# A change to a kernel

A Trainium2 kernel in raw Bass. Each change is traced through the code before it is run; then its result is given, and at the end why.

## The inputs

From the reference program:

~~~python
D_MODEL = 1024
BATCH = 1
SEQ = 256
DEPTH = 2
N_MIXERS = 2
N_SSM_LAYERS = (DEPTH + 1) // 2
N_ATTN_LAYERS = DEPTH // 2
SSM_WIDTH = D_MODEL
SSM_GROUP = 16
SSM_GROUPS = SSM_WIDTH // SSM_GROUP
SSM_STATE = 64
DT_MIN = 1e-3
DT_MAX = 1e-1
HEAD_DIM = 128
N_HEADS = D_MODEL // HEAD_DIM
ATTN_WIDTH = N_HEADS * HEAD_DIM
ROT_DIM = HEAD_DIM // 4
ROPE_THETA = 500000.0
MOBA_BLOCK = 256
MOBA_TOPK = 3
Q_CHUNK = 128
NORM_EPS = 1e-6
MLA_HEADS = 8
MLA_NOPE = 64
MLA_ROPE = 32
MLA_V = 64
MLA_Q_RANK = 256
MLA_KV_RANK = 128
Q_BLOCK = 128
CONV_CH = 512
CONV_WIDTH = 31
RET_HEADS = 4
RET_DK = 128
RET_DV = 256
RET_CHUNK = 128
FFN_HIDDEN = -(-8 * D_MODEL // (3 * 256)) * 256
N_BRANCH = 3
ROPE_BASE = 10000.0
EPS = 1e-6
IN_SPLITS = (MLA_Q_RANK, MLA_KV_RANK, MLA_ROPE, 2 * CONV_CH,
             RET_HEADS * RET_DK, RET_HEADS * RET_DK, RET_HEADS * RET_DV, RET_HEADS * RET_DV,
             N_BRANCH * D_MODEL)
_drawn_inputs = setup_inputs
def setup_inputs(seed=0):
    out = dict(first_inputs(seed))
    for name, value in second_inputs(seed + 1).items():
        if name != "x":
            out[name + "_2"] = value
    return out
def setup_inputs(seed=0):
    import zlib
    import numpy as np
    out = dict(_drawn_inputs(seed))
    spreads = {}
    factors = {'norm_g': 3.538,
     'ssm_a_re': 43.493,
     'ssm_b_glu': 8.0,
     'attn_q_gain': 8.0,
     'attn_k_gain': 8.0,
     'ln_ffn_post_2': 16.783,
     'mla_q_norm_2': 21.819,
     'mla_kv_norm_2': 8.0,
     'conv_ln_g_2': 22.512,
     'conv_ln_b_2': 23.856,
     'ret_gn_g_2': 27.552,
     'ln_mix_post_2': 8.0,
     'ln_ffn_pre_2': 3.658,
     'conv_b_dw_2': 8.0,
     'ret_decay_logits_2': 29.72}
    for name, (base, spread) in spreads.items():
        noise = np.random.default_rng([zlib.crc32(name.encode()), seed]).standard_normal(out[name].shape)
        drawn = base * np.exp(spread * noise) if base else spread * noise
        out[name] = __import__('jax').numpy.asarray(drawn.astype(out[name].dtype))
    for name, factor in factors.items():
        out[name] = (out[name] * factor).astype(out[name].dtype)
    return out
~~~

## The kernel

This version passes the check below. Parts that the changes do not touch are left out, as marked.

~~~python
import math
from contextlib import ExitStack
import numpy as np
import concourse.bass as bass
from concourse import mybir
F32 = mybir.dt.float32
F32R = mybir.dt.float32r
I32 = mybir.dt.int32
ALU = mybir.AluOpType
ACT = mybir.ActivationFunctionType
AX = mybir.AxisListType.X
P = 128
SEQ = 256
TT = SEQ // P
D = 1024
DT = D // P
# ... lines 17 to 19 left out
NSUB = SEQ // SUB
Q = GROUPS // 2
PARTS = 4
PQ = Q // PARTS
PCOLS = D // PARTS
JB = P // NSUB
GB = GROUPS // PARTS // JB
HEADS, HD = 8, 128
ROT = HD // 4
# ... lines 29 to 32 left out
CONV, TAPS = 512, 31
# ... lines 34 to 38 left out
R = 4
SLOT = 1024
def weight_plan():
    chunks = []
    def add(name, n, width, ktiles):
        slots = [(k, min(2, ktiles - k)) for k in range(0, ktiles, 2)]
# ... lines 45 to 86 left out
NORMS = ["hn", "h1"] + [f"L{l}.{n}" for l in range(DEPTH2) for n in ("h", "h2")]
# ... lines 88 to 114 left out
def build(nc, stream, consts, x_in, ssm_ab, ssm_ldt, ssm_bc, rows, qk_gain, positions, decay, conv_p, lat_gain, out):
# ... lines 116 to 120 left out
    with ctx:
# ... lines 122 to 125 left out
        raw = sb("weights_raw", [P, R, SLOT])
        w_hi = sb("weights_hi", [P, R, SLOT], F32R)
        w_lo = sb("weights_lo", [P, R, SLOT], F32R)
# ... lines 129 to 131 left out
        hT = sb("h_T", [P, TT, D])
# ... lines 133 to 142 left out
        with ExitStack() as s0:
            f0_hi = sb("hn_F_hi", [P, DT, SEQ], F32R, s0)
            f0_lo = sb("hn_F_lo", [P, DT, SEQ], F32R, s0)
        with ExitStack() as s0:
            mm = sb("toeplitz", [P, 2, SUB, PCOLS], F32, s0)
        f_hi = sb("act_F_hi", [P, DT, SEQ], F32R)
        f_lo = sb("act_F_lo", [P, DT, SEQ], F32R)
        with ExitStack() as s1:
# ... lines 151 to 158 left out
            turn = sb("turns", [P, 2, Q, NSUB], F32, s1)
# ... lines 160 to 175 left out
            yT = hT
        with ExitStack() as s2:
# ... lines 178 to 181 left out
            qkg = sb("qk_gain", [P, 2, HD], F32, s2)
            sq = sb("squares", [P, TT, 512], F32, s2)
            ropt = sb("rope_tmp", [P, TT, 4, 64], F32, s2)
            a_qk = sb("a_qk_F", [P, 2, 512], F32, s2)
            a_s = sb("a_scores", [P, 2, TT, SEQ], F32, s2)
            a_p = sb("a_probs", [P, 2, TT, SEQ], F32, s2)
            a_pt = sb("a_probs_T", [P, 2, TT, TT, P], F32, s2)
            a_st = sb("a_stat", [P, 2, 8], F32, s2)
# ... lines 190 to 224 left out
        rv = hT
# ... lines 226 to 229 left out
        raw_in = [sem(f"weights_in{i}") for i in range(R)]
# ... lines 231 to 235 left out
        turned_lo = sem("turned_lo_made")
# ... lines 237 to 271 left out
        gelu_made = sem("gelu_made")
# ... lines 273 to 349 left out
        mix_at, turn_at = {}, {}
# ... lines 351 to 380 left out
        GAINS = [("norm0", rows_normed, 2), ("d_skip", gelu_made, 4), ("b_glu", glu_biased, 4),
# ... lines 382 to 394 left out
        def splitter(make):
            state = [0]
            def upto(n):
                while state[0] < min(n, NS):
                    make(state[0])
                    state[0] += 1
            return upto
# ... lines 402 to 407 left out
        def _(pe):
# ... lines 409 to 411 left out
            def f_tiles(chunk):
# ... lines 413 to 418 left out
                if ".conv_o." in chunk:
                    return f_hi, f_lo, 4
                return (f0_hi, f0_lo, 0) if chunk.startswith("ssm_in") else (f_hi, f_lo, 0)
            def run(n):
                nonlocal pos
                for _ in range(n):
                    s = slots[pos]
                    c = table[s["chunk"]]
                    par, w = c["index"] % 2, s["width"]
                    hi, lo, k0 = f_tiles(s["chunk"])
                    first, last = pos == c["first"], pos == c["first"] + c["n"] - 1
                    pe.wait_ge(lo_made, pos + 1)
                    for t in range(TT):
                        if first and acc_user[par]:
                            who, value = reader_of(acc_user[par], t)
                            pe.wait_ge(who, value)
                        for kk in range(s["nk"]):
                            k = k0 + s["k"] + kk
                            wh = w_hi[:, pos % R, kk * w:(kk + 1) * w]
                            wl = w_lo[:, pos % R, kk * w:(kk + 1) * w]
                            xh, xl = (f[:, k, t * P:(t + 1) * P] for f in (hi, lo))
                            o = acc[par][t][:, 0:w]
                            pe.matmul(o, xh, wh, start=first and kk == 0, stop=False)
                            pe.matmul(o, xl, wh, start=False, stop=False)
                            i = pe.matmul(o, xh, wl, start=False, stop=last and kk == s["nk"] - 1)
                    i.then_inc(slot_used, 1)
                    acc_user[par] = s["chunk"]
                    pos += 1
            def mix(name, who, value):
                n = len(mix_at)
                mix_at[name] = (n, pos)
                if mix_user[n % 2]:
# ... lines 451 to 458 stand in the diff
                        pe.wait_ge(turned_lo, n - 1)
                    for t in range(TT):
                        who, value = ready(t, k)
                        pe.wait_ge(who, value)
# ... lines 463 to 474 stand in the diff
                return lambda t, k: tensor[:, t, k * P:(k + 1) * P]
            pe.wait_ge(consts_in, 16)
            turn("hn", DT, tiles_of(hT), lambda t, k: (rows_normed, t + 1), True)
            run(12)
            def taps_and_turned_b(qd):
                pe.wait_ge(b_mats_made, qd + 1)
                pe.wait_ge(c_paired, 2 * (qd + 1))
                b = mix(f"ssm{qd}.taps", taps_out, qd + 1)
# ... lines 483 to 538 left out
                                          stop=(c == 1), skip_group_check=True)
                            if q == PQ - 1 and c == 1:
                                i.then_inc(y_ready, 1)
            taps_and_turned_b(0)
            state_terms(0)
            for qd in range(PARTS):
                if qd + 1 < PARTS:
                    taps_and_turned_b(qd + 1)
# ... lines 547 to 558 stand in the diff
                    n = min(per_gap, spare)
                    run(n)
                    spare -= n
                for i in range(n_heads + 1):
                    h, done = i - 1, base + i
                    if i < n_heads:
                        b = mix(f"{tag}.qk{i}", qk_copied, done + 1)
                        for n, src in enumerate((src_q, src_k)):
                            for t in range(TT):
                                x = pe.transpose(b[0:dk, (2 * n + t) * P:(2 * n + t + 1) * P], src(t, i), ident)
                        x.then_inc(mixed, 1)
                    fill_gap()
                    if i > 0:
                        pe.wait_ge(probs_made, 2 * done)
                        b = mix(f"{tag}.pt{h}", probs_T_copied, done)
                        for qt in range(TT):
                            for kt in range(TT):
                                x = pe.transpose(b[:, (2 * qt + kt) * P:(2 * qt + kt + 1) * P],
                                                 probs[:, h % 2, qt, kt * P:(kt + 1) * P], ident)
                        x.then_inc(mixed, 1)
                    if i < n_heads:
                        pe.wait_ge(qk_copied, done + 1)
                        b = mix(f"{tag}.s{i}", *((scores_masked, done + 1) if masked else (probs_made, 2 * done + 2)))
                        for qt in range(TT):
                            x = pe.matmul(b[:, qt * SEQ:(qt + 1) * SEQ], qk[0:dk, i % 2, qt * P:(qt + 1) * P],
                                          qk[0:dk, i % 2, SEQ:2 * SEQ], start=True, stop=True)
                        x.then_inc(mixed, 1)
                    fill_gap()
                    if i > 0:
                        pe.wait_ge(probs_T_copied, done)
                        pe.wait_ge(v_copied if masked else mla_v_copied, v_ready(h))
                        b = mix(f"{tag}.o{h}", outs_scaled, 2 * done)
                        for qt in range(TT):
                            for kt in range(TT):
                                x = pe.matmul(b[:, qt * dv:(qt + 1) * dv], probs_t[:, h % 2, qt, kt, :],
                                              src_v(kt, h), start=(kt == 0), stop=(kt == TT - 1))
                        x.then_inc(mixed, 1)
# ... lines 596 to 602 stand in the diff
                turn(f"L{l}.h", DT, tiles_of(hT), lambda t, k: (rows_normed, 4 + 4 * l + t + 1), True)
                run(8)
                turn(f"L{l}.lat", 3, tiles_of(cnT), lambda t, k: (lat_rows, 2 * l + t + 1))
                split_made()
                run(12)
                pe.wait_ge(conv_glu_rows, TT * (l + 1))
                for n in range(2):
                    b = mix(f"L{l}.cin{n}", conv_in, 2 * l + n + 1)
# ... lines 611 to 617 left out
                heads(f"L{l}.mla", MLA_H, MQK, MV, lambda t, h: mq[:, t, h, :], lambda t, h: mk[:, t, h, :],
                      lambda t, h: mv[:, t, h, :], m_qk, m_p, m_pt, HEADS + MLA_H * l, False,
                      lambda h: 4 * (l + 1), 36, 2)
                pe.wait_ge(ret_roped, 2 * TT * (l + 1))
                for h in range(RH):
                    b = mix(f"L{l}.rqk{h}", ret_qk_copied, RH * l + h + 1)
                    for n, src in enumerate((rqT, rkT)):
                        for t in range(TT):
                            x = pe.transpose(b[:, (2 * n + t) * P:(2 * n + t + 1) * P], src[:, t, h * RDK:(h + 1) * RDK], ident)
# ... lines 627 to 645 left out
                turn(f"L{l}.mo", 4, lambda t, k: mo[:, t, 2 * k:2 * k + 2, :].rearrange("p h d -> p (h d)"),
                     lambda t, k: (outs_scaled, 2 * (HEADS + MLA_H * (l + 1))))
# ... lines 648 to 665 left out
                turn(f"L{l}.ro", DT, tiles_of(hT), lambda t, k: (ret_rows, 2 * l + t + 1), True)
                run(4)
                turn(f"L{l}.merged", DT, lambda t, k: gat[:, 0, t, k * P:(k + 1) * P], lambda t, k: (merged, 4 * l + 2 * (k // 4) + t + 1), True)
                run(4)
                turn(f"L{l}.h2", DT, tiles_of(hT), lambda t, k: (rows_normed, 6 + 4 * l + t + 1), True)
                for c in range(HT // 2 + 1):
                    if 0 < c < HT // 2:
                        run(4)
                    if c > 0:
                        turn(f"L{l}.hid{c - 1}", 2, lambda t, k: fh[:, (c - 1) % 2, t, k * P:(k + 1) * P],
# ... lines 676 to 681 left out
        def _(sp):
# ... lines 683 to 698 left out
            def y_to_rows(qd):
# ... lines 700 to 706 left out
                for t in range(TT):
                    sp.dma_start(yT[:, t, cols], y_scr[t * P:(t + 1) * P, cols]).then_inc(y_in, 16)
# ... lines 709 to 714 left out
            for s, d in enumerate(slots):
                n = d["nk"] * d["width"]
                if s >= R:
                    sp.wait_ge(lo_made, s - R + 1)
                src = stream[d["off"]:d["off"] + P * n].rearrange("(p n) -> p n", p=P)
                sp.dma_start(raw[:, s % R, 0:n], src).then_inc(raw_in[s % R], 16)
# ... lines 721 to 723 left out
                if s == 18:
                    toeplitz(0)
                    for qd in range(PARTS):
                        if qd + 1 < PARTS:
                            toeplitz(qd + 1)
                        if qd + 2 < PARTS:
# ... lines 730 to 735 left out
        def _(act):
            pos = 0
            def make_hi(s):
                n = slots[s]["nk"] * slots[s]["width"]
                act.wait_ge(raw_in[s % R], 16 * (s // R + 1))
                if s >= R:
                    act.wait_ge(slot_used, s - R + 1)
                act.activation(w_hi[:, s % R, 0:n], raw[:, s % R, 0:n], ACT.Copy).then_inc(hi_made, 1)
            splits = splitter(make_hi)
            def take(name):
                n, p = mix_at[name]
                splits(p + R - 1)
                act.wait_ge(mixed, n + 1)
                return mx[n % 2]
            def run(n):
                nonlocal pos
                for name, end in chunks_ending(pos, pos + n):
# ... lines 753 to 760 stand in the diff
                    nk = min(2, ktiles - k)
                    act.activation(dst[:, k0 + k:k0 + k + nk, :], tp[n % 2][:, 0:nk * SEQ].rearrange("p (k t) -> p k t", t=SEQ),
                                   ACT.Copy, scale=scale).then_inc(turned_hi, 1)
            last_squares = None
            def squares(src, total, done, value):
                nonlocal last_squares
                if last_squares:
                    act.wait_ge(last_squares[0], last_squares[1])
                act.activation(junk[:, 0:src.shape[1]], src, ACT.Square, accum_out=total).then_inc(done, 1)
                last_squares = (done, value)
            def square_sums(name, ready, value, each=1):
                a = stats_of(name, 4)
                for t in range(TT):
                    act.wait_ge(ready, value + t * each)
                    squares(xT[:, t, :], a[:, t:t + 1], norm_sums, 2 * NORMS.index(name) + t + 1)
            def evac(name):
# ... lines 777 to 782 left out
                if kind == "glu." and name[0] != "L":
                    for t in range(TT):
                        act.wait_ge(glu_biased, 2 * i + t + 1)
                        part = junk[:, 512 * t:512 * (t + 1)]
                        act.activation(part, part, ACT.Tanh, scale=0.5).then_inc(glu_tanh, 1)
                    return
                for t, b in enumerate(banks_of(act, name)):
# ... lines 790 to 794 left out
                    elif kind == "ssm_in.":
                        act.activation(zT[:, t, odd], b, ACT.Tanh, scale=0.5).then_inc(z_tanh, 1)
# ... lines 797 to 803 left out
                    elif kind == "attn_in.":
                        act.activation(szT[:, t, odd], b, ACT.Tanh, scale=0.5).then_inc(attn_z_tanh, 1)
# ... lines 806 to 813 left out
                    elif kind == "glu.":
                        act.activation(gt[:, t, :], b, ACT.Tanh, scale=0.5).then_inc(read, 1)
# ... lines 816 to 823 left out
                    elif kind == "ret.":
                        act.activation(rg[:, t, odd], b, ACT.Tanh, scale=0.5).then_inc(ret_g_tanh, 1)
                    elif kind == "gate.":
                        act.activation(gat[:, i // 2, t, odd], b, ACT.Tanh, scale=0.5).then_inc(read, 1)
                    elif kind in ("out.", "down."):
                        a = stats_of(f"L{l}.{kind}post", 8)
                        squares(b, a[:, 2 * t + i:2 * t + i + 1], post_sums,
                                8 * l + (kind == "down.") * 4 + 2 * i + t + 1)
                    elif kind == "ffn.":
                        n = HT * l + 2 * i + t
                        if n >= 4:
# ... lines 835 to 840 stand in the diff
            act.activation(par[:, 2, :], par[:, 0, :], ACT.Exp).then_inc(ssm_mag, 1)
# ... lines 842 to 849 stand in the diff
                    act.wait_ge(mixed, mix_at[f"ssm{qd - 1}.taps"][0] + 1)
                for e in range(2):
                    rowsel = slice(64 * e, 64 * e + 64)
                    for c in range(2):
                        x = act.activation(cp2[rowsel, c, :, e, :], bc[rowsel, 2 + c, :, PQ * qd:PQ * (qd + 1)].rearrange("p c q -> p q c"), ACT.Copy)
                    x.then_inc(c_paired, 1)
            def taps_and_turned_b(qd):
                b = take(f"ssm{qd}.taps")
# ... lines 858 to 869 left out
                if qd + 1 < PARTS:
# ... lines 871 to 881 left out
            def gelu_tanh(qd):
                act.wait_ge(gelu_in, qd + 1)
                act.activation(gw[:, :, :], gw[:, :, :], ACT.Tanh, scale=math.sqrt(2.0 / math.pi)).then_inc(gelu_tanh_made, 1)
# ... lines 885 to 891 left out
                    act.wait_ge(y_ready, 2 * qd - 2)
                act.activation(ug[:, qd % 2, :, :], b[:, :].rearrange("p (g k) -> p g k", k=P), ACT.Copy).then_inc(u_groups_copied, 1)
            act.wait_ge(c_pairs_zero, 1)
            act.wait_ge(c_negated, 1)
            pair_c(0)
            taps_and_turned_b(0)
            u_groups(0)
            for qd in range(PARTS):
# ... lines 900 to 916 stand in the diff
                    n = min(per_gap, spare)
                    run(n)
                    spare -= n
                for i in range(n_heads + 1):
                    if i < n_heads:
                        b = take(f"{tag}.qk{i}")
                        act.activation(qk[0:dk, i % 2, :], b[0:dk, :], ACT.Copy).then_inc(qk_copied, 1)
                    gap()
                    if i > 0:
                        b = take(f"{tag}.pt{i - 1}")
                        act.activation(probs_t[:, (i - 1) % 2, :, :, :].rearrange("p a b c -> p (a b c)"), b[:, :],
                                       ACT.Copy).then_inc(probs_T_copied, 1)
                    if i < n_heads:
                        b = take(f"{tag}.s{i}")
                        act.wait_ge(max_found, base + i + 1)
                        for t in range(TT):
                            src, col, scale = ((a_s[:, i % 2, t, :], t, 1.0) if masked else
                                               (b[:, t * SEQ:(t + 1) * SEQ], 6 + t, MQK ** -0.5))
                            act.activation(probs[:, i % 2, t, :], src, ACT.Exp, bias=stt[:, i % 2, col:col + 1], scale=scale,
                                           accum_out=stt[:, i % 2, 2 + t:3 + t]).then_inc(probs_made, 1)
# ... lines 937 to 943 stand in the diff
                square_sums(f"L{l}.h", *((x_normed, 4 * l - 1) if l else (x_updated, 7)))
                turn_hi(f"L{l}.h", f_hi, DT)
                run(12)
                turn_hi(f"L{l}.lat", c_hi, 3)
                run(12)
                act.wait_ge(pads_zero, l + 1)
                for n in range(2):
                    b = take(f"L{l}.cin{n}")
                    act.activation(cp[:, 2 * n:2 * n + 2, PAD:PAD + SEQ], b[:, :].rearrange("p (k t) -> p k t", t=SEQ),
                                   ACT.Copy, scale=0.5).then_inc(conv_in, 1)
                heads(f"L{l}.mla", MLA_H, MQK, m_qk, m_p, m_pt, m_st, HEADS + MLA_H * l, False, 36, 2)
# ... lines 955 to 965 left out
                turn_hi(f"L{l}.mo", f_hi, 4)
                run(4)
                for n in range(2):
                    b = take(f"L{l}.cn{n}")
                    for kk in range(2):
                        k = 2 * n + kk
                        act.activation(cacc[:, k, :], b[:, kk * SEQ:(kk + 1) * SEQ], ACT.Identity,
                                       scale=cfp[:, k, TAPS + 1:TAPS + 2], bias=cfp[:, k, TAPS + 2:TAPS + 3]).then_inc(conv_affine, 1)
                act.wait_ge(conv_affine, 4 * l + 4)
                flat = cacc[:, :, :].rearrange("p k t -> p (k t)")
                act.activation(junk[:, :], flat, ACT.Tanh, scale=0.5).then_inc(conv_out_tanh, 1)
                act.wait_ge(conv_silu, l + 1)
                act.activation(f_hi[:, 4:8, :].rearrange("p k t -> p (k t)"), flat, ACT.Copy, scale=0.5).then_inc(conv_hi, 1)
                run(4)
                turn_hi(f"L{l}.ro", f_hi, DT, 0.5)
                run(8)
                turn_hi(f"L{l}.merged", f_hi, DT, 0.5)
                run(8)
                square_sums(f"L{l}.h2", x_normed, 4 * l + 1)
                turn_hi(f"L{l}.h2", f_hi, DT)
                for c in range(HT // 2 + 1):
                    if c < HT // 2:
                        run(4)
                    if c > 0:
                        turn_hi(f"L{l}.hid{c - 1}", h2_hi, 2, 0.5, 2 * (c - 1))
                run(22)
        @block.vector
        def _(dve):
            count = Count()
            pos = 0
            def make_lo(s):
                n = slots[s]["nk"] * slots[s]["width"]
                dve.wait_ge(hi_made, s + 1)
                if s >= R:
                    dve.wait_ge(slot_used, s - R + 1)
                dve.tensor_tensor(w_lo[:, s % R, 0:n], raw[:, s % R, 0:n], w_hi[:, s % R, 0:n].bitcast(F32),
                                  ALU.subtract).then_inc(lo_made, 1)
            splits = splitter(make_lo)
            def take(name):
                n, p = mix_at[name]
                splits(p + R - 1)
                dve.wait_ge(mixed, n + 1)
                return mx[n % 2]
            def run(n):
                nonlocal pos
                for name, end in chunks_ending(pos, pos + n):
# ... lines 1012 to 1019 stand in the diff
                    nk = min(2, ktiles - k)
                    dve.scalar_tensor_tensor(out=lo[:, k0 + k:k0 + k + nk, :].rearrange("p k t -> p (k t)"),
                                             in0=tp[n % 2][:, 0:nk * SEQ], scalar=scale,
                                             in1=hi[:, k0 + k:k0 + k + nk, :].rearrange("p k t -> p (k t)").bitcast(F32),
                                             op0=ALU.mult, op1=ALU.subtract).then_inc(turned_lo, 1)
            def stt(o, a, s, b, op0=ALU.mult, op1=ALU.mult):
                return dve.scalar_tensor_tensor(out=o, in0=a, scalar=s, in1=b, op0=op0, op1=op1)
            def tt(o, a, b, op):
# ... lines 1028 to 1039 left out
            def apply_norm(no, gain):
                g = gain_row(dve, gain)
                a = stats_of(NORMS[no], 4)
                for t in range(TT):
                    dve.wait_ge(norm_roots, 2 * no + t + 1)
                    stt(hT[:, t, :], xT[:, t, :], a[:, 2 + t:3 + t], g).then_inc(rows_normed, 1)
            def evac(name):
# ... lines 1047 to 1063 left out
                for t, b in enumerate(banks_of(dve, name)):
# ... lines 1065 to 1097 left out
                    elif kind in ("out.", "down."):
                        dve.wait_ge(post_sums, 8 * l + (kind == "down.") * 4 + 2 * i + t + 1)
                        g = gain_row(dve, f"L{l}.mix_post" if kind == "out." else f"L{l}.ffn_post")
                        tt(hT[:, t, cols], b, g[:, cols], ALU.mult).then_inc(read, 1)
# ... lines 1102 to 1107 left out
                if kind == "glu." and name[0] != "L":
                    for t in range(TT):
                        dve.wait_ge(glu_tanh, 2 * i + t + 1)
                        stt(yT[:, t, cols], junk[:, 512 * t:512 * (t + 1)], 1.0, yT[:, t, cols], ALU.add).then_inc(glu_rows_half, 1)
                        dve.wait_ge(glu_rows_half, 2 * i + t + 1)
                        tt(yT[:, t, cols], yT[:, t, cols], zT[:, t, cols], ALU.mult).then_inc(glu_rows, 1)
            dve.memset(minus_half[:, :], -0.5).then_inc(minus_half_set, 1)
            dve.memset(cp2[:, :, :, :, :], 0.0).then_inc(c_pairs_zero, 1)
# ... lines 1116 to 1121 stand in the diff
            ang = flat[:, 0:N_ANG]
            turns_w, cos_w, sin_w = (flat[:, k * N_ANG:(k + 1) * N_ANG] for k in (1, 2, 3))
            lr, li = ab[:, 0, :], ab[:, 1, :]
            dve.tensor_copy(posf[:, :], posi[:, :]).then_inc(dve_steps, count())
            dve.wait_ge(dt_exp, 1)
            tt(par[:, 0, :], lr, pdt[:, :], ALU.mult).then_inc(ssm_rates, 1)
            tt(ang[:, 0:Q], li, pdt[:, :], ALU.mult).then_inc(dve_steps, count())
            dve.wait_ge(dve_steps, count.n)
# ... lines 1130 to 1135 left out
            for w, quarter in ((sin_w, 0.0), (cos_w, 0.25)):
# ... lines 1137 to 1142 left out
                stt(w, turns_w, -PI_B, w, ALU.mult, ALU.add).then_inc(dve_steps, count())
                dve.wait_ge(dve_steps, count.n)
                stt(w, turns_w, -PI_C, w, ALU.mult, ALU.add).then_inc(dve_steps, count())
                dve.wait_ge(dve_steps, count.n)
                if quarter:
                    ts(w, w, math.pi / 2, None, ALU.add).then_inc(dve_steps, count())
                    dve.wait_ge(dve_steps, count.n)
                last = ts(w, w, PI_IN, -PI_IN, ALU.min, ALU.max)
# ... lines 1151 to 1158 stand in the diff
            dve.tensor_copy(rcs[:, :, :, :].rearrange("p a t n -> p a (t n)"), both[:, :, Q:Q + RDK]).then_inc(dve_steps, count())
            dve.tensor_copy(mcs[:, :, :, :].rearrange("p a t n -> p a (t n)"), both[:, :, Q + RDK:N_ANG]).then_inc(dve_steps, count())
            dve.tensor_copy(par[:, 3:5, :], both[:, :, 0:Q]).then_inc(dve_steps, count())
            splits(R + 2)
            dve.wait_ge(dve_steps, count.n)
            c_, sn_, mag = par[:, 3, :], par[:, 4, :], par[:, 2, :]
            tt(pw[:, 0, 1, :], mag, c_, ALU.mult).then_inc(dve_steps, count())
            tt(pw[:, 1, 1, :], mag, sn_, ALU.mult).then_inc(dve_steps, count())
            w4 = [par[:, k, :] for k in (16, 17, 18, 19)]
            for k in range(3):
                src = (c_, sn_) if k == 0 else (par[:, 14, :], par[:, 15, :])
                cmul(par[:, 14, :], par[:, 15, :], *src, *src, w4)
# ... lines 1171 to 1173 left out
            splits(R + 4)
# ... lines 1175 to 1186 left out
            splits(R + 6)
# ... lines 1188 to 1205 left out
            splits(R + 7)
# ... lines 1207 to 1240 left out
            def scan_states(qd):
# ... lines 1242 to 1244 left out
                ec, es = (turn[:, c, q0:q0 + PQ, :] for c in range(2))
# ... lines 1246 to 1259 left out
                if qd > 1:
                    dve.wait_ge(gelu_made, qd - 1)
# ... lines 1262 to 1272 left out
            def gelu(qd):
# ... lines 1274 to 1276 left out
                y, u, gg = yT[:, :, cols], uT[:, :, cols], gw[:, :, :]
                dve.wait_ge(states_made, min(qd + 2, PARTS))
                if qd > 0:
                    dve.wait_ge(gelu_made, qd)
# ... lines 1281 to 1290 left out
                stt(y, gg, 1.0, y, ALU.add).then_inc(gelu_made, 1)
            splits(R + 9)
            b_mats(0)
            run(16)
            dve.wait_ge(slot_used, 16)
            dve.memset(mm[:, :, :, :], 0.0).then_inc(toeplitz_zero, 1)
            b_mats(1)
            for qd in range(PARTS):
                scan_states(qd)
                if qd + 2 < PARTS:
# ... lines 1301 to 1308 stand in the diff
            def qk_norm_rope(i):
                a = stats_of(f"qk{i}", 16)
                dst = (qT, kT)[i // 2]
                part = slice((i % 2) * 512, (i % 2 + 1) * 512)
                for t in range(TT):
                    dve.wait_ge(squares_made, 2 * i + t + 1)
                    dve.tensor_reduce(a[:, 4 * t:4 * t + 4], sq[:, t, :].rearrange("p (h d) -> p h d", d=HD), AX, ALU.add).then_inc(squares_summed, 1)
                dve.wait_ge(qk_roots, i + 1)
                dve.wait_ge(qk_gain_in, 32)
                v = [dst[:, t, part].rearrange("p (h d) -> p h d", d=HD) for t in range(TT)]
                for t in range(TT):
                    tt(v[t], v[t], a[:, 8 + 4 * t:12 + 4 * t].unsqueeze(2).broadcast_to([P, 4, HD]), ALU.mult).then_inc(dve_steps, count())
                dve.wait_ge(dve_steps, count.n)
                for t in range(TT):
                    tt(v[t], v[t], qkg[:, i // 2, :].unsqueeze(1).broadcast_to([P, 4, HD]), ALU.mult).then_inc(dve_steps, count())
# ... lines 1324 to 1339 left out
            def heads(tag, n_heads, dv, stt_, base, masked, out_of, spare, per_gap, extra):
                def gap():
                    nonlocal spare
                    n = min(per_gap, spare)
                    run(n)
                    spare -= n
                for i in range(n_heads + 1):
                    gap()
                    if i < n_heads:
                        b = take(f"{tag}.s{i}")
                        sc = b[:, :].rearrange("p (t k) -> p t k", t=TT)
                        m = stt_[:, i % 2, :]
                        if masked:
                            src = a_s[:, i % 2, :, :]
                            mask = cst[:, C_MASK:C_MASK + TT * SEQ].rearrange("p (t k) -> p t k", t=TT)
                            stt(src, sc, HD ** -0.5, mask, ALU.mult, ALU.add).then_inc(scores_masked, 1)
                            dve.wait_ge(scores_masked, base + i + 1)
                            dve.tensor_reduce(m[:, 0:2], src, AX, ALU.max, negate=True).then_inc(max_found, 1)
                        else:
                            dve.tensor_reduce(m[:, 0:2], sc, AX, ALU.max, negate=True).then_inc(dve_steps, count())
                            dve.wait_ge(dve_steps, count.n)
                            ts(m[:, 6:8], m[:, 0:2], MQK ** -0.5, None, ALU.mult).then_inc(max_found, 1)
                    extra(i)
                    gap()
                    if i > 0:
                        h = i - 1
                        dve.wait_ge(probs_made, 2 * (base + h + 1))
                        m = stt_[:, h % 2, :]
                        dve.reciprocal(m[:, 4:6], m[:, 2:4]).then_inc(dve_steps, count())
                        b = take(f"{tag}.o{h}")
                        dve.wait_ge(dve_steps, count.n)
                        for t in range(TT):
                            ts(out_of(t, h), b[:, t * dv:(t + 1) * dv], m[:, 4 + t:5 + t], None, ALU.mult).then_inc(outs_scaled, 1)
# ... lines 1373 to 1379 stand in the diff
            tt(lgw[:, 0, :], lgw[:, 2, :], lgw[:, 5, :], ALU.max).then_inc(decay_abs, 1)
            dve.wait_ge(decay_exp, 1)
            e_, s_, s2_, p_ = (lgw[:, k, :] for k in (1, 2, 3, 4))
            ts(p_, e_, 2.0, None, ALU.add).then_inc(dve_steps, count())
            dve.wait_ge(dve_steps, count.n)
            dve.reciprocal(s2_, p_).then_inc(dve_steps, count())
            dve.wait_ge(dve_steps, count.n)
            tt(s_, e_, s2_, ALU.mult).then_inc(dve_steps, count())
            dve.wait_ge(dve_steps, count.n)
            tt(s2_, s_, s_, ALU.mult).then_inc(dve_steps, count())
            dve.wait_ge(dve_steps, count.n)
            ts(p_, s2_, 1.0 / 21, None, ALU.mult).then_inc(dve_steps, count())
            dve.wait_ge(dve_steps, count.n)
            for k in range(19, 1, -2):
                stt(p_, p_, 1.0 / k, s2_, ALU.add, ALU.mult).then_inc(dve_steps, count())
                dve.wait_ge(dve_steps, count.n)
            stt(p_, p_, 1.0, s_, ALU.add, ALU.mult).then_inc(dve_steps, count())
# ... lines 1397 to 1403 stand in the diff
                tt(hT[:, t, :], hT[:, t, :], szT[:, t, :], ALU.mult).then_inc(attn_rows, 1)
            turn_lo("attn_o", f_hi, f_lo, DT, 0.5)
            run(8)
            def latent(l):
                a = stats_of(f"L{l}.lat", 8)
                dve.wait_ge(lat_roots, l + 1)
                dve.wait_ge(layer_params_in, 48 * (l + 1))
                for t in range(TT):
# ... lines 1412 to 1457 left out
            def residual(no, l, kind):
# ... lines 1459 to 1461 left out
                for t in range(TT):
                    dve.wait_ge(post_roots, 2 * no + t + 1)
                    stt(xT[:, t, :], hT[:, t, :], a[:, 6 + t:7 + t], xT[:, t, :], ALU.mult, ALU.add).then_inc(x_normed, 1)
            for l in range(DEPTH2):
# ... lines 1466 to 1468 left out
                apply_norm(2 + 2 * l, f"L{l}.mix_pre")
                dve.memset(cp[:, :, 0:PAD], 0.0)
                dve.memset(cp[:, :, PAD + SEQ:], 0.0).then_inc(pads_zero, 1)
                turn_lo(f"L{l}.h", f_hi, f_lo, DT)
                run(12)
                turn_lo(f"L{l}.lat", c_hi, c_lo, 3)
# ... lines 1475 to 1489 left out
                def extra(i):
# ... lines 1491 to 1493 left out
                    splits(pos + R)
                    taps(mid, b)
                heads(f"L{l}.mla", MLA_H, MV, m_st, HEADS + MLA_H * l, False, lambda t, h: mo[:, t, h, :], 36, 2, extra)
# ... lines 1497 to 1510 left out
                turn_lo(f"L{l}.mo", f_hi, f_lo, 4)
# ... lines 1512 to 1540 left out
                for t in range(TT):
                    for h in range(RH):
                        n = RH * t + h
                        e = slice(h * RDV, (h + 1) * RDV)
                        stt(hT[:, t, e], o_of(t, h), r[:, 2 * n:2 * n + 1], rg[:, t, e], ALU.subtract, ALU.mult).then_inc(dve_steps, count())
# ... lines 1546 to 1548 left out
                for t in range(TT):
                    for h in range(RH):
                        n = RH * t + h
                        e = slice(h * RDV, (h + 1) * RDV)
                        i = stt(hT[:, t, e], hT[:, t, e], r[:, 16 + n:17 + n], g[:, e])
# ... lines 1554 to 1560 left out
                stt(f_lo[:, 4:8, :].rearrange("p k t -> p (k t)"), flat, 0.5,
                    f_hi[:, 4:8, :].rearrange("p k t -> p (k t)").bitcast(F32), ALU.mult, ALU.subtract).then_inc(conv_split, 1)
                run(4)
                turn_lo(f"L{l}.ro", f_hi, f_lo, DT, 0.5)
                run(8)
                turn_lo(f"L{l}.merged", f_hi, f_lo, DT, 0.5)
# ... lines 1567 to 1569 left out
                apply_norm(3 + 2 * l, f"L{l}.ffn_pre")
                turn_lo(f"L{l}.h2", f_hi, f_lo, DT)
                for c in range(HT // 2 + 1):
                    if c < HT // 2:
                        run(4)
                    if c > 0:
                        turn_lo(f"L{l}.hid{c - 1}", h2_hi, h2_lo, 2, 0.5, 2 * (c - 1))
# ... lines 1577 to 1579 left out
        def _(pool):
# ... lines 1581 to 1605 left out
            pool.memset(turn[:, 0, :, 0:1], 1.0).then_inc(pool_steps, count())
            pool.memset(turn[:, 1, :, 0:1], 0.0).then_inc(pool_steps, count())
# ... lines 1608 to 1612 left out
            while n < NSUB:
                a_r, a_i = (turn[:, c, :, 0:n] for c in range(2))
# ... lines 1615 to 1617 left out
                for o, x, y, op in ((0, b_r, b_i, ALU.subtract), (1, b_i, b_r, ALU.add)):
# ... lines 1619 to 1621 left out
                    tt(turn[:, o, :, n:2 * n], w0, w1, op).then_inc(pool_steps, count())
# ... lines 1623 to 1657 left out
            for qd in range(1, PARTS):
# ... lines 1659 to 1665 left out
            for i in range(4):
                pool.wait_ge(squares_summed, 2 * i + 2)
                a = stats_of(f"qk{i}", 16)
                roots(a[:, 8:16], a[:, 0:8], HD, qk_roots)
# ... lines 1670 to 1782 left out
~~~

## The check

Each version is built for the chip and then run in the instruction-level simulator with its race detector on. The run must end, and the outputs must be finite and agree with the reference within bounds. A version can fail by a data race, a semaphore race, a deadlock, NaN or inf, wrong values, a read of memory that it has not written, or a refusal by the build. The simulator fills memory that was never written with NaN and refuses most reads of bytes that still belong to an earlier tile. The race detector takes semaphore waits and drains, with what follows from them, as order. Queue order serves between TensorE's matmuls and transposes, except in the row-tile case below; on another engine it does not order a compute instruction's write after an earlier compute instruction's read, whatever the distance. It also counts as data races, when nothing orders them, two engines on one PSUM bank and 32-partition quadrant, reads included; two matmuls from different row tiles of one tiling mode into one bank and quadrant; and two Pool instructions in which different Q7 cores both read or both write the same 16 partitions, the cores being counted from each operand's start partition. A wait on an engine's compute instruction covers its earlier compute instructions. Most reads of SBUF or PSUM bytes last written under another tensor's name are refused, padding included.

## Change 1, to the kernel above

~~~diff
--- before.py
+++ after.py
@@ -451,8 +451,18 @@
                     pe.wait_ge(mix_user[n % 2][0], mix_user[n % 2][1])
                 mix_user[n % 2] = (who, value)
                 return mx[n % 2]
-            def turn(name, ktiles, src, ready, feeds=False):
+            def turn(name, ktiles, src, ready, feeds=False, late=None):
+                start = len(turn_at)
+                fed = start
+                def feed(upto):
+                    nonlocal fed
+                    while fed < upto:
+                        fed += 1
+                        pe.wait_ge(turned_lo, fed)
+                        run(1)
                 for k in range(0, ktiles, 2):
+                    if k == late:
+                        feed(len(turn_at))
                     n = len(turn_at)
                     turn_at[f"{name}.{k // 2}"] = (n, pos)
                     if n >= 2:
@@ -463,12 +473,10 @@
                         for kk in range(min(2, ktiles - k)):
                             i = pe.transpose(tp[n % 2][:, kk * SEQ + t * P:kk * SEQ + (t + 1) * P], src(t, k + kk), ident)
                     i.then_inc(turned, 1)
-                    if feeds and k >= 4:
-                        run(1)
+                    if feeds:
+                        feed(n - 1)
                 if feeds:
-                    for back in range(min(2, ktiles // 2) - 1, -1, -1):
-                        pe.wait_ge(turned_lo, len(turn_at) - back)
-                        run(1)
+                    feed(len(turn_at))
             def split_made():
                 pe.wait_ge(turned_lo, len(turn_at))
             def tiles_of(tensor):
@@ -547,12 +555,12 @@
                     state_terms(qd + 1)
                 outputs(qd)
             pe.wait_ge(y_copied, 2 * PARTS)
-            turn("y", DT, tiles_of(yT), lambda t, k: (gelu_made, k // 2 + 1), True)
+            turn("y", DT, tiles_of(yT), lambda t, k: (gelu_made, k // 2 + 1), True, DT - 2)
             run(4)
             turn("yg", DT, tiles_of(yT), lambda t, k: (glu_rows, 2 * (k // 4) + t + 1), True)
             run(4)
             turn("h1", DT, tiles_of(hT), lambda t, k: (rows_normed, 2 + t + 1), True)
-            run(12)
+            run(15)
             def heads(tag, n_heads, dk, dv, src_q, src_k, src_v, qk, probs, probs_t, base, masked, v_ready, spare, per_gap):
                 def fill_gap():
                     nonlocal spare
@@ -596,7 +604,7 @@
             pe.wait_ge(attn_qk_roped, 8)
             heads("attn", HEADS, HD, HD, lambda t, h: qT[:, t, h * HD:(h + 1) * HD],
                   lambda t, h: kT[:, t, h * HD:(h + 1) * HD], lambda t, h: vT[:, t, h * HD:(h + 1) * HD],
-                  a_qk, a_p, a_pt, 0, True, lambda h: 2 * (h // 4) + 2, 16, 1)
+                  a_qk, a_p, a_pt, 0, True, lambda h: 2 * (h // 4) + 2, 13, 1)
             turn("attn_o", DT, tiles_of(hT), lambda t, k: (attn_rows, t + 1), True)
             run(4)
             for l in range(DEPTH2):
@@ -753,8 +761,8 @@
                     splits(end + R - 1)
                     evac(name)
                 pos += n
-            def turn_hi(name, dst, ktiles, scale=1.0, k0=0):
-                for k in range(0, ktiles, 2):
+            def turn_hi(name, dst, ktiles, scale=1.0, k0=0, begin=0):
+                for k in range(begin, ktiles, 2):
                     n, p = turn_at[f"{name}.{k // 2}"]
                     splits(p + R - 1)
                     act.wait_ge(turned, n + 1)
@@ -835,6 +843,7 @@
                             act.wait_ge(ffn_rows, n - 3)
                         act.activation(ft[:, i % 2, t, :], b[:, 0:FCH], ACT.Tanh, scale=0.5).then_inc(ffn_tanh, 1)
             square_sums("hn", x_ld, 16, 0)
+            turn_hi("hn", f0_hi, DT)
             act.wait_ge(ssm_in, 64)
             act.activation(pdt[:, :], pdt[:, :], ACT.Exp).then_inc(dt_exp, 1)
             act.wait_ge(ssm_rates, 1)
@@ -842,8 +851,6 @@
             act.wait_ge(angles, 1)
             flat = sw[:, :, :, :].rearrange("p a q k -> p (a q k)")
             act.activation(flat[:, 2 * N_ANG:4 * N_ANG], flat[:, 2 * N_ANG:4 * N_ANG], ACT.Sin).then_inc(sines, 1)
-            splits(R - 1)
-            turn_hi("hn", f0_hi, DT)
             run(16)
             def pair_c(qd):
                 if qd > 0:
@@ -900,17 +907,19 @@
                 if qd + 1 < PARTS:
                     taps_and_turned_b(qd + 1)
                     u_groups(qd + 1)
-                if qd > 0:
+                if 0 < qd < PARTS - 1:
                     gelu_tanh(qd - 1)
                 y_out(qd)
+            gelu_tanh(PARTS - 2)
+            turn_hi("y", f_hi, DT - 2, 0.5)
             gelu_tanh(PARTS - 1)
-            turn_hi("y", f_hi, DT, 0.5)
+            turn_hi("y", f_hi, DT, 0.5, begin=DT - 2)
             run(8)
             turn_hi("yg", f_hi, DT, 0.125)
             run(8)
             square_sums("h1", x_updated, 3)
             turn_hi("h1", f_hi, DT)
-            run(16)
+            run(19)
             def heads(tag, n_heads, dk, qk, probs, probs_t, stt, base, masked, spare, per_gap):
                 def gap():
                     nonlocal spare
@@ -937,7 +946,7 @@
                     gap()
             act.wait_ge(decay_abs, 1)
             act.activation(lgw[:, 1, :], lgw[:, 0, :], ACT.Exp, scale=-1.0).then_inc(decay_exp, 1)
-            heads("attn", HEADS, HD, a_qk, a_p, a_pt, a_st, 0, True, 16, 1)
+            heads("attn", HEADS, HD, a_qk, a_p, a_pt, a_st, 0, True, 13, 1)
             turn_hi("attn_o", f_hi, DT, 0.5)
             run(8)
             for l in range(DEPTH2):
@@ -1012,8 +1021,8 @@
                     splits(end + R - 1)
                     evac(name)
                 pos += n
-            def turn_lo(name, hi, lo, ktiles, scale=1.0, k0=0):
-                for k in range(0, ktiles, 2):
+            def turn_lo(name, hi, lo, ktiles, scale=1.0, k0=0, begin=0):
+                for k in range(begin, ktiles, 2):
                     n, p = turn_at[f"{name}.{k // 2}"]
                     splits(p + R - 1)
                     dve.wait_ge(turned_hi, n + 1)
@@ -1116,6 +1125,8 @@
             dve.memset(pw[:, 0, 0, :], 1.0).then_inc(dve_steps, count())
             dve.memset(pw[:, 1, 0, :], 0.0).then_inc(dve_steps, count())
             dve.memset(st[:, :, :, :, 0:1], 0.0).then_inc(dve_steps, count())
+            apply_norm(0, "norm0")
+            turn_lo("hn", f0_hi, f0_lo, DT)
             dve.wait_ge(consts_in, 16)
             dve.wait_ge(ssm_in, 64)
             flat = sw[:, :, :, :].rearrange("p a q k -> p (a q k)")
@@ -1151,8 +1162,6 @@
                 if not quarter:
                     last.then_inc(dve_steps, count())
             last.then_inc(angles, 1)
-            apply_norm(0, "norm0")
-            turn_lo("hn", f0_hi, f0_lo, DT)
             dve.wait_ge(sines, 1)
             dve.wait_ge(ssm_mag, 1)
             both = flat[:, 2 * N_ANG:4 * N_ANG].rearrange("p (a n) -> p a n", a=2)
@@ -1301,8 +1310,9 @@
                     b_mats(qd + 2)
                 if qd > 0:
                     gelu(qd - 1)
+            turn_lo("y", f_hi, f_lo, DT - 2, 0.5)
             gelu(PARTS - 1)
-            turn_lo("y", f_hi, f_lo, DT, 0.5)
+            turn_lo("y", f_hi, f_lo, DT, 0.5, begin=DT - 2)
             run(8)
             turn_lo("yg", f_hi, f_lo, DT, 0.125)
             run(8)
@@ -1373,7 +1383,7 @@
             dve.wait_ge(x_updated, 4)
             apply_norm(1, "norm1")
             turn_lo("h1", f_hi, f_lo, DT)
-            run(16)
+            run(19)
             dve.wait_ge(decay_in, 16)
             ts(lgw[:, 2, :], lgw[:, 5, :], -1.0, None, ALU.mult).then_inc(dve_steps, count())
             dve.wait_ge(dve_steps, count.n)
@@ -1397,7 +1407,7 @@
             ts(e_, lgw[:, 5, :], 0.0, None, ALU.min).then_inc(dve_steps, count())
             dve.wait_ge(dve_steps, count.n)
             stt(lg[:, :], p_, -2.0, e_, ALU.mult, ALU.add).then_inc(dve_steps, count())
-            heads("attn", HEADS, HD, a_st, 0, True, lambda t, h: hT[:, t, h * HD:(h + 1) * HD], 16, 1, lambda i: None)
+            heads("attn", HEADS, HD, a_st, 0, True, lambda t, h: hT[:, t, h * HD:(h + 1) * HD], 13, 1, lambda i: None)
             dve.wait_ge(outs_scaled, 2 * HEADS)
             dve.wait_ge(attn_z_silu, 4)
             for t in range(TT):
~~~

### Trace

1. The diff in order.
 - PE `turn`: gains `late` and an inner `feed`; touches `turned_lo` waits, `pos`, `turn_at`.
 - PE `turn("y")`: `late=DT - 2`, i.e. 6. PE h1: `run(12)` to `run(15)`. PE attn `heads`: spare 16 to 13.
 - ACT `turn_hi`: gains `begin`. `turn_hi("hn")` moves before the `ssm_in` wait and `splits(R - 1)` goes. `gelu_tanh(2)` moves after `y_out(3)`; "y" splits 3 + 1 around `gelu_tanh(3)`; `run(19)`, spare 13.
 - DVE `turn_lo`: gains `begin`. `apply_norm(0)` and `turn_lo("hn")` move ahead of the angle work; "y" splits around `gelu(3)`; `run(19)`, spare 13.

2. `feed` without `late`. With `start=S`: after k=0, n=S, `feed(S-1)` does nothing; after k=2, `feed(S)` nothing; after k=4, `feed(S+1)` waits `turned_lo` S+1 and runs one slot; after k=6, one more; the final `feed(S+4)` runs two. That is four slots, as before (two in the loop, two at the end). `fed` counts globally, as `turn_at` does, so the values match the cumulative `turned_lo`. `late=None` never equals k.

3. `feed` for "y". k=4 ends with `feed(S+1)`: slot 16 runs (4 + 12 slots precede). At k=6 `len(turn_at)` is S+3, so slots 17 and 18 run, each after its turn's low half. The k=6 turn is recorded with p=19; `feed(S+2)` is empty and the last `feed(S+4)` runs slot 19. Four in all. Slots 16, 17, 18 hold k tiles 0-1, 2-3, 4-5 by `(k, min(2, ktiles - k)) for k in range(0, ktiles, 2)`, so none reads a tile not yet turned.

4. Do slots 16 to 18 have weights? y.0 to y.2 are recorded with p=16, so ACT and DVE both do `splits(19)`, covering indices up to 18; PE needs `lo_made` 19 at most. It is exactly enough. For y.3, p=19 gives `splits(22)`. Index 21 needs `slot_used` 18: PE has used 16, 17, 18 (count 19) after `turned_lo` S+3, which DVE gives before `gelu(3)`. The raw loads of 19 to 21 need `lo_made` 16 to 18, also met. The sync queue reaches them after its block at `s == 18`, whose row copies need `y_out`, already done by ACT. No cycle.

5. Does moving `gelu_tanh(2)` behind `y_out(3)` deadlock? DVE at qd=3 does `scan_states(3)` first, then `gelu(2)`, which needs the tanh. `scan_states(3)` waits `gelu_made` 2, given by `gelu(1)`, whose tanh ACT issued at qd=2 before `y_out(2)`. PE `outputs(3)` follows the states of part 3, so `y_out(3)` does not need `gelu(2)` in the printed lines. The split target there is 19, reached by DVE's `run(16)` (16+3). ACT then makes `gelu_tanh(2)`, DVE finishes `gelu(2)`, and PE's wait `gelu_made` 3 for k=4 passes. The bodies of `outputs` and `y_out` are partly left out.

6. Is the last pair in order? ACT: `turn_hi` y.0 to y.2, `gelu_tanh(3)`, y.3. DVE: `turn_lo` y.0 to y.2, `gelu(3)`, y.3. PE: y.2 transposes, wait S+3, then `gelu_made` 4. DVE needs ACT's y.2 high half, which needs only PE's y.2; then `gelu(3)` meets `gelu_tanh(3)`. The orders agree. PE reads columns 512 to 767 for k=4,5, while `gelu(3)` touches 768 to 1023.

7. Does the earlier `f_hi` write hit live `mm` bytes? `f_hi` and `f_lo` (8 KiB each per partition) follow the closed scope of `mm`, so they can share its bytes. ACT writes after `turned`, incremented by a transpose PE issues after all of `outputs(3)` and after `y_copied` 8; the wait covers PE's earlier matmul reads. DVE follows through `turned_hi`. Ordered. Tiles 6 and 7 are written under the new name before slot 19 reads them.

8. "hn" on the three engines. DVE `apply_norm(0)` gives `rows_normed` 1, 2; PE transposes; ACT `turn_hi` waits `turned`; DVE `turn_lo` waits `turned_hi`. ACT's `dt_exp` now follows all four turns, and DVE waits `dt_exp` only after its own four. Same order on both. Removed `splits(R - 1)`: hn.0 does `splits(0 + 3)` itself; hn.3 has p=1, hence `splits(4)`, and indices below R need no `slot_used`. `xT` is ordered by `norm_roots`, which follow ACT's sums after `x_ld`. `turn_lo` touches no `count`, so `dve_steps` values stay consistent. PE has its own `consts_in` wait for `ident`; DVE's, now later, still precedes its visible constants work.

9. What could block the early norm? Pool's `norm_roots` for "hn" lie in left-out lines. Were Pool to wait for `angles` first, this would hang; nothing printed shows that. The printed rotation building in `turn` comes after those lines. `minus_half` is still set before the norm on DVE.

10. h1 and the run of 19. Let B be the position before h1. PE goes to B+19: four q/k chunks (16 slots) and three of v0. Before heads, ACT and DVE see a last chunk end at B+16 and split to B+19, so PE's `lo_made` B+19 is met exactly. Hi index 18 needs `slot_used` B+15. The v0 chunk reuses accumulator 0 after chunk 2's evacuation, which both `run(19)` calls include. Totals are 4+15+13 = 32, as 4+12+16, and 19+13 = 32 on the others.

11. Gaps in heads. Ends move to gap indices 0, 4, 8, 12. Gap 0: DVE comes first with `splits(B+23)`. Index 19 needs ACT's hi, made by `take("attn.qk0")`, p=B+19, so `splits(B+22)`, needing `slot_used` B+18, met. PE runs index 19 on `lo_made` B+20. DVE's index 22 needs ACT's gap 0, needing `slot_used` B+19, met. ACT's evacuation then waits for PE's index 19, which waits for no later DVE work.

12. A middle gap, index 4 (i=2). PE qk2 is mix 6 from heads' start and waits for mix 4 (s1), read by `scores_masked` 2. DVE's `take(o0)` has p=B+23, target 26; ACT reaches it in `take(qk2)`, splitting before its `mixed` wait; index 25 needs `slot_used` 22, given at gap 2. Index 24, first of chunk 6, waits for v0's read at gap 0. The last end, gap 12 at i=6, comes before the 18 gaps run out. v is ready earlier than before: gap 0 for `v_ready(0)`=2, gap 4 for `v_ready(4)`=4 against i=5. Closed.

13. PSUM and semaphores: `tp` reuse still waits `turned_lo` n-1, and DVE reads a bank only after ACT's `turned_hi`. The Trainium skill counts concurrent access by two engines to one bank and quadrant as a collision; these waits exclude it. No operand shape or allocation changes.

14. Forecast: every count that became tight (19 for slots 16-18, B+19 for v0) is met exactly. The riskiest new access is the early `f_hi` write over `mm`, closed by `act.wait_ge(turned, n + 1)` after `outputs(3)`. What remains is Pool's left-out order before `norm_roots`. A pass is expected.

Verdict before the run: it passes the check (chance of passing: 86 in 100).

### Result

The version passed the check.

## Why change 1 passed

A near version deadlocked:

~~~text
DeadlockException: Deadlock detected!
simulate(): machine quiescent with 36 timeline(s) still parked — deadlock:
  core 0 I-10021: parked on SemWait { wait: SyncWait { sync_type: semaphore, id: 107, ant_name: Some("weights_hi_made"), wait_mode: sem_ge_imm, wait_value: Some(1), wait_reg: None }, receive_overhead_ns: 7 }
  core 0 I-13343: parked on SemWait { wait: SyncWait { sync_type: semaphore, id: 124, ant_name: Some("turn_base"), wait_mode: sem_ge_imm, wait_value: Some(1), wait_reg: None }, receive_overhead_ns: 35 }
[cut]
~~~

From that version to this one:

~~~diff
--- before.py
+++ after.py
@@ -844,4 +844,5 @@
                         act.activation(ft[:, i % 2, t, :], b[:, 0:FCH], ACT.Tanh, scale=0.5).then_inc(ffn_tanh, 1)
             square_sums("hn", x_ld, 16, 0)
+            turn_hi("hn", f0_hi, DT)
             act.wait_ge(ssm_in, 64)
             act.activation(pdt[:, :], pdt[:, :], ACT.Exp).then_inc(dt_exp, 1)
@@ -851,6 +852,4 @@
             flat = sw[:, :, :, :].rearrange("p a q k -> p (a q k)")
             act.activation(flat[:, 2 * N_ANG:4 * N_ANG], flat[:, 2 * N_ANG:4 * N_ANG], ACT.Sin).then_inc(sines, 1)
-            splits(R - 1)
-            turn_hi("hn", f0_hi, DT)
             run(16)
             def pair_c(qd):
~~~

The riskiest move is DVE's: `apply_norm(0, "norm0")` and `turn_lo("hn", f0_hi, f0_lo, DT)` now stand before the `ssm_rates` and `angles` increments. `turn_lo` begins with `splits(p + R - 1)`, and `make_lo(0)` does `dve.wait_ge(hi_made, s + 1)`, that is 1. So ACT must make its first high half before any wait on DVE's later work. It does: `turn_hi("hn", f0_hi, DT)` follows `square_sums("hn", x_ld, 16, 0)` at once, and its first `splits` call covers slots 0 to 2.

The near version kept ACT's `splits(R - 1)` and `turn_hi` after the sine. ACT then stops at `act.wait_ge(ssm_rates, 1)`, which DVE increments only after `turn_lo`, while DVE stops at `hi_made`. The message shows that wait: `weights_hi_made` for 1, likely `make_lo(0)`. ACT's parked wait is not in the printed part. The `turn_base` wait is likely downstream. Before the change DVE had issued both increments ahead of its turn, so ACT's late placement was safe.

The deciding rule comes from the code: each engine's program stops at its wait, so ACT must not wait for `ssm_rates` ahead of its `hn` half where DVE increments it only after its own. The y split makes no such cycle, as ACT and DVE both do three pairs, then part 3's gelu, then the last pair.

On a chip. No chip run of this version is shown, and a pass in the simulator leaves that open.

The trace in hindsight. The forecast was right. Step 8 decided it: "ACT's `dt_exp` now follows all four turns, and DVE waits `dt_exp` only after its own four." It also replaced the removed `splits(R - 1)` with the call inside `turn_hi`. It did not spell out the `ssm_rates` and `hi_made` cycle that the opposite order makes.

Recounted: y slots 16 to 18 need `lo_made` 19; with 32 slots before h1, v0's third slot needs `lo_made` 51, and the chunk end gives 32 + 16 + 3 = 51.

Steps 5 and 9 rested on left-out lines, the bodies of `outputs` and `y_out` and Pool's order before `norm_roots`. The completed simulator run settles both doubts for this program.

To carry over. When one engine's half of a paired step is moved ahead of increments that the other engine waits for, check that the other half also moves ahead of those waits, including waits hidden in helpers such as `splits`.
